# Two-layer modulated transformer trunk with two attention kinds and squared-ReLU MLPs

A Trainium2 kernel in raw Bass, and a series of changes to it. Each change is traced through the code, then its result is given.

The sync engine streams weight blocks into the four-slot `raw` ring and modulation tiles into the four-slot `ada_w` ring. For each of a block's eight sub-steps the scalar engine writes the rounded part into `w_hi`, the vector engine writes the remainder into `w_lo`, and the tensor engine multiplies hi and lo activations with them into one half of `pair`. Modulation vectors are built on the vector engine by accumulating `ada_w` tiles into the two halves of `acc`, which ones matmuls sum across partitions into `turn`. Attention units, transposes, norms and residuals run as hooks between sub-steps. Everything is ordered by counting semaphores such as `hi_ready`, `lo_ready`, `used`, `ada_added`, `t_full`, `t_free` and `bc_free`; `lo_ready` is seeded with 8 and `ada_added` with 4.

## The inputs

The reference program's inputs, by name, type and shape:

~~~text
x: float32 [1, 256, 2048]
c: float32 [1, 2048]
w_ada: float32 [2, 2048, 12288]
b_ada: float32 [2, 12288]
ln_mix_g: float32 [2, 2048]
ln_mix_b: float32 [2, 2048]
ln_mlp_g: float32 [2, 2048]
ln_mlp_b: float32 [2, 2048]
w_up: float32 [2, 2048, 8192]
w_down: float32 [2, 8192, 2048]
a_w_qkv: float32 [1, 2048, 6144]
a_w_o: float32 [1, 2048, 2048]
a_lambda_q1: float32 [1, 128]
a_lambda_k1: float32 [1, 128]
a_lambda_q2: float32 [1, 128]
a_lambda_k2: float32 [1, 128]
a_subln_g: float32 [1, 256]
b_w_qkv: float32 [1, 2048, 2560]
b_b_qkv: float32 [1, 2560]
b_sinks: float32 [1, 32]
b_w_o: float32 [1, 2048, 2048]
b_b_o: float32 [1, 2048]
~~~

## The kernel

This version passes the check below. Parts that the changes do not touch are left out, as marked.

~~~python
import math
from contextlib import ExitStack
import numpy as np
import concourse.bass as bass
from concourse import mybir
F32 = mybir.dt.float32
F32R = mybir.dt.float32r
BF16 = mybir.dt.bfloat16
ALU = mybir.AluOpType
ACT = mybir.ActivationFunctionType
AX_X = mybir.AxisListType.X
ds = bass.ds
P = 128
D = 2048
S = 256
NT = S // P
DEPTH = 2
KT = D // P
NC = 512
NCH = D // NC
SUB = 8
SPLITS = 4
RAW = 4
DFF = 4 * D
QUARTERS = DFF // D
HA, DHA = 8, 128
HB, DHB, KVB = 32, 64, 4
THETA = 10000.0
EPS = 1e-5
ALPHA = (2 * DEPTH) ** 0.25
LAM_INIT = 0.8 - 0.6 * math.exp(-0.3 * 0)
SCALE_A = DHA ** -0.5
SCALE_B = DHB ** -0.5
ADA_W = 1024
ADA_SLOTS = 4
MASKED = -1e30
T0_B = 1 + 2 + 16 + 4 * QUARTERS
CHUNKS = [(0, 0), (0, 1), (1, 0), (1, 1), (0, 2), (1, 2), (0, 3), (1, 3)]
HALF = 4
MOD = {(0, "a"): 0, (0, "m"): 2, (1, "a"): 4, (1, "m"): 6}
MLP_BLOCKS = 28
MLP_ADA = {1: [5], 2: [1, 5], 4: [1, 3, 5, 7], 5: [0, 1, 3, 5, 7], 6: [0, 1, 3, 5, 6, 7]}
ADA_A = {2: [0, 1], 4: [1, 3, 5, 7], 5: [0, 1, 2, 5, 6], 6: [0, 1, 2, 4, 6, 7], 7: [0, 1, 2, 4, 5, 6, 7],
         8: [0, 1, 2, 3, 4, 5, 6, 7]}
PIECES_A = [4, 5, 5, 7, 6, 7, 7, 6, 7, 7, 6, 7, 8, 7, 5, 2]
UNITS_A = 2 * HA
S_BASE = (UNITS_A, 0)
LEAD = (-4, -1, 2, 5)
UNIT_AT = {24 * (u // 4 + 1) + LEAD[u % 4]: u for u in range(UNITS_A)}
PAIRED = [(0, 0), (0, 1), (1, 0), (1, 1), (0, 2), (1, 2), (0, 3), (1, 3)]
PAIRED_SUB = [(j, n) for j in range(2) for n in range(4)] + [(0, 4), (0, 5), (1, 4), (1, 5), (0, 6), (1, 6), (0, 7), (1, 7)]
PAIRED_RAW = [(0, 0), (0, 1), (1, 0), (1, 1), (2, 0), (3, 0), (2, 1), (3, 1)]
UNITS_B = HB
UNIT_AT_B = {8 * (50 + i) + 3 + k: 8 * i + k for i in range(NCH) for k in range(8)}
PIECES_B = [4, 6, 3, 3, 3, 5, 6, 2, 0]
ADA_B = {0: [], 2: [0, 1], 3: [1, 5, 7], 4: [4, 5, 6, 7], 5: [1, 2, 5, 6, 7], 6: [0, 1, 2, 5, 6, 7]}
def mlp_pieces(i, halves):
    return (MLP_ADA[(i + 1) * 16 * halves // MLP_BLOCKS - i * 16 * halves // MLP_BLOCKS] if i < MLP_BLOCKS else [])
def mlp_sum(i, halves):
    return {-(-MLP_BLOCKS * (k + 1) // halves): k for k in range(halves)}.get(i)
class Count:
    def __init__(self):
        self.n = 0
    def at(self, plus=0, times=1, over=1):
        return ((self.n // over) + plus) * times
class State:
# ... lines 67 to 78 left out
def trunk(nc, x_in, c_in, w_ada, b_ada, ln_mix_g, ln_mix_b, ln_mlp_g, ln_mlp_b, w_up, w_down,
          a_w_qkv, a_w_o, a_lambda_q1, a_lambda_k1, a_lambda_q2, a_lambda_k2, a_subln_g,
          b_w_qkv, b_b_qkv, b_sinks, b_w_o, b_b_o, ident_in, mask_in, rope_a_in, rope_b_in, out):
    with ExitStack() as ctx:
        place = [-(-nc.sbuf_base // 32) * 32]
        def sb(name, shape, dt=F32, at=None):
            if at is None:
                at = place[0]
                place[0] += -(-int(np.prod(shape[1:])) * 4 // 32) * 32
            return nc.alloc_sbuf_tensor_at(name, shape, dt, offset=at)
        def sem(name):
            return ctx.enter_context(nc.semaphore(name))
        raw = sb("raw", [P, RAW, 4, NC])
        w_hi = sb("w_hi", [P, SPLITS, 2, NC], F32R)
        w_lo = sb("w_lo", [P, SPLITS, 2, NC], F32R)
        h_hi = sb("h_hi", [P, KT, S], F32R)
        h_lo = sb("h_lo", [P, KT, S], F32R)
        f_at = place[0]
        f_hi = sb("f_hi", [P, KT, S], F32R)
        f_lo = sb("f_lo", [P, KT, S], F32R)
        x = sb("x", [P, NT, D])
        y = sb("y", [P, NT, D])
        ada_w = sb("ada_w", [P, ADA_SLOTS, ADA_W])
        acc = sb("acc", [P, 2, ADA_W])
        gate = sb("gate", [P, D])
        bc = sb("bc", [P, 2, 2, NC])
        work = sb("work", [P, 3, NT, NC])
        ident = sb("ident", [P, P])
        ones = sb("ones", [P, P])
        mask32 = sb("mask32", [P, 2 * P + 1])
        mask = sb("mask", [P, 2 * P + 1], BF16)
        not_first = sb("not_first", [P, 1])
        ident16 = sb("ident16", [P, P], BF16)
# ... lines 112 to 128 left out
        R, RR, SQ = work[:, 0], work[:, 1], work[:, 2]
# ... lines 130 to 147 left out
        pair = ctx.enter_context(nc.psum_tensor("pair", [P, 2, NT, NC], F32))
        turn = ctx.enter_context(nc.psum_tensor("turn", [P, 2, 2 * NC], F32))
# ... lines 150 to 154 left out
        turned_b = turn[:, 1, 0:NC].rearrange("p (h k) -> p h k", h=2)
        values_b = turn[:, 1, NC:NC + 2 * P].rearrange("p (h q) -> p h q", h=2)
        def unit_b(u):
            i, pairs, odd, qt = u // 8, u // 4 % 2, u // 2 % 2, u % 2
            return i, 2 * pairs, slice(odd * DHB, (odd + 1) * DHB), qt, slice(qt * P, (qt + 1) * P)
        T = [turn[:, 0].rearrange("p (k s) -> p k s", s=S), turn[:, 1].rearrange("p (k s) -> p k s", s=S)]
        raw_arrived = [sem(f"raw_arrived{i}") for i in range(RAW)]
        hi_ready = sem("hi_ready")
        lo_ready = sem("lo_ready")
        used = sem("used")
        evacuated = sem("evacuated")
        ada_arrived = [sem(f"ada_arrived{i}") for i in range(ADA_SLOTS)]
        ada_added = sem("ada_added")
        t_full = [sem("t0_full"), sem("t1_full")]
        t_free = [sem("t0_free"), sem("t1_free")]
        roped = sem("roped")
        f_ready = sem("f_ready")
        h_hi_ready = sem("h_hi_ready")
        first_half = sem("first_half")
        last_arrived = sem("last_arrived")
        chunk_turned = sem("chunk_turned")
        chunk_scaled = sem("chunk_scaled")
        h_ready = sem("h_ready")
        xn_ready = sem("xn_ready")
        var_ready = sem("var_ready")
# ... lines 180 to 212 left out
        def chunk(tile):
            return tile.rearrange("p t n -> p (t n)").rearrange("p (k s) -> p k s", s=S)
        def wait(eng, s, value):
            if not (isinstance(value, int) and value <= 0):
                eng.wait_ge(s, value)
        def span(start, n):
            return slice(start, start + n)
        def w_rows(w, row, col):
            return w[span(row, 4 * P), span(col, NC)].rearrange("(k p) n -> p k n", p=P)
        def ada_src(layer, part, half, kt):
            col = part * D + half * ADA_W
            return w_ada[layer, kt * P:(kt + 1) * P, span(col, ADA_W)]
        block = ctx.enter_context(nc.Block())
        @block.sync
        def _(sp):
            st = State()
            def load_ada(src):
                a = st.ada
                wait(sp, ada_added, a.at(1))
                sp.dma_start(ada_w[:, a.n % ADA_SLOTS], src).then_inc(ada_arrived[a.n % ADA_SLOTS], 16)
                a.n += 1
            def load_block(src, ada=(), ada_of=None, after_pair=False):
                b = st.block
                for q in range(RAW):
                    sp.wait_ge(lo_ready, b.at(0, SUB) + 2 * q + 2 + (1 if after_pair and q == 2 else 0))
                    sp.dma_start(raw[:, q], src(q)).then_inc(raw_arrived[q], 16)
                    for n in ada:
                        if n // 2 == q:
                            load_ada(ada_of())
                b.n += 1
            def half_stream(layer, part, half):
                k = iter(range(KT))
                return lambda: ada_src(layer, part, half, next(k))
            sp.dma_start(ident[:], ident_in).then_inc(loads, 16)
            sp.dma_start(mask32[:], mask_in).then_inc(loads, 16)
            sp.dma_start(rope_a[:], rope_a_in.rearrange("(t p) c f -> p t c f", p=P)).then_inc(loads, 16)
            sp.dma_start(rope_b[:], rope_b_in.rearrange("(t p) c f -> p t c f", p=P)).then_inc(loads, 16)
            for i, v in enumerate((a_lambda_q1, a_lambda_k1, a_lambda_q2, a_lambda_k2)):
                sp.dma_start(SQ[:, 0, i * P:(i + 1) * P], v[0].partition_broadcast(P)).then_inc(loads, 16)
            sp.dma_start(sink[:], b_sinks[0].partition_broadcast(P)).then_inc(loads, 16)
            sp.wait_ge(cleared, 1)
            sp.dma_start(R[0:KT, 0, 0:P], c_in.rearrange("o (k p) -> (o k) p", p=P)).then_inc(vec_in, 16)
            sp.dma_start(R[32:34, 0, 0:P], a_subln_g.rearrange("o (k p) -> (o k) p", p=P)).then_inc(vec_in, 16)
            for i, v in enumerate((ln_mix_g, ln_mix_b, ln_mlp_g, ln_mlp_b)):
                sp.dma_start(R[32 * i:32 * i + 32, 0, P:2 * P],
                             v.rearrange("l (k p) -> (l k) p", p=P)).then_inc(vec_in, 16)
            for l in range(DEPTH):
                sp.dma_start(R[0:96, 0, (2 + l) * P:(3 + l) * P],
                             b_ada[l:l + 1].rearrange("o (k p) -> (o k) p", p=P)).then_inc(vec_in, 16)
            sp.dma_start(x[:], x_in.rearrange("o (t p) d -> p (o t) d", p=P)).then_inc(x_loaded, 16)
            for it in range(2):
                for half in range(2):
                    for kt in range(KT):
                        load_ada(ada_src(0, it, half, kt))
            def qkv_a(col):
                return lambda q: w_rows(a_w_qkv[0], q * 4 * P, col)
            tiles_a = iter([ada_src(0, part, half, kt) for part in (2, 3, 4) for half in range(2) for kt in range(KT)])
            def of_a():
                return next(tiles_a)
            for i in range(12):
                load_block(qkv_a(i % 3 * D + i // 3 * NC), ADA_A[PIECES_A[i]], of_a)
            def paired(w, i):
                def src(q):
                    j, r = PAIRED[4 * i + q]
                    return w_rows(w, r * 4 * P, j * NC)
                return src
# ... lines 279 to 282 left out
            def mlp(layer):
                def up(f, j):
                    col = f * D + j * NC
                    return lambda q: w_rows(w_up[layer], q * 4 * P, col)
                def down(f, j):
                    return lambda q: w_rows(w_down[layer], f * D + q * 4 * P, j * NC)
                load_block(up(0, 0))
                parts = [(1, 0), (1, 1), (1, 3), (1, 4), (0, 5)] if layer == 0 else [(1, 5)]
                tiles = iter([ada_src(l, part, half, kt) for l, part in parts for half in range(2) for kt in range(KT)])
                def of():
                    return next(tiles)
                for b in range(8 * QUARTERS - 1):
                    it, i = b // 8, b % 8
                    src = up(it, i + 1) if i < 3 else down(it, i - 3) if i < 7 else up(it + 1, 0)
                    load_block(src, mlp_pieces(b, 2 * len(parts)), of)
            mlp(0)
            tiles = iter([ada_src(1, 2, half, kt) for half in range(2) for kt in range(KT)])
            def of():
                return next(tiles)
# ... lines 302 to 309 left out
            for i in range(NT * NCH):
                t, j = i // NCH, i % NCH
                sp.wait_ge(x_affine, 3 * NCH + i + 1)
                sp.dma_start(out_v[:, t, j * NC:(j + 1) * NC], x[:, t, j * NC:(j + 1) * NC]).then_inc(stored, 16)
            sp.wait_ge(stored, 16 * NT * NCH)
        @block.scalar
        def _(act):
            st = State()
            def split_hi(n, order=None):
                b = st.block
                q, part = order[n] if order else (n // 2, n % 2)
# ... lines 321 to 324 left out
            def block_done(b):
                act.wait_ge(used, (b + 1) * SUB + SPLITS)
            def block_(before=None, later=None, n0=0, n1=SUB, hooks=None, beside=None, at=1, order=None):
                for n in range(n0, n1):
                    split_hi(n, order)
                    if before and n == at:
                        before(st.block.at(-1), (st.block.n - 1) % 2)
                    if beside:
                        beside(SUB * st.block.n + n)
                    if later and n == later[0]:
                        later[1]()
                    if hooks and n in hooks:
                        hooks[n]()
                if n1 == SUB:
                    st.block.n += 1
            def up_relu(b, pp):
                block_done(b)
                wait(act, t_full[0], st.t0.at())
                act.activation(R, pair[:, pp], ACT.Relu).then_inc(evacuated, 1)
            def up_square(j):
                def run():
                    act.wait_ge(t_full[0], st.t0.at(1))
                    wait(act, f_ready, st.up.at())
                    act.activation(SQ.rearrange("p t n -> p (t n)"), turn[:, 0], ACT.Square)
                    act.activation(f_hi[:, 4 * j:4 * j + 4], T[0], ACT.Square).then_inc(t_free[0], 1)
                    st.t0.n += 1
                    st.up.n += 1
                return run
            def turned_half(dst, t, scale):
                def run():
                    act.wait_ge(t_full[0], st.t0.at(1))
                    act.activation(dst[:, :, t * P:(t + 1) * P], T_a, ACT.Copy, scale=scale).then_inc(t_free[0], 1)
                    st.t0.n += 1
                return run
            def turned_pair(dst, b, t, scale):
                def run():
                    act.wait_ge(t_full[0], st.t0.at(1))
                    act.activation(dst[:, :, t * P:(t + 1) * P],
                                   pair[:, (b + 1) % 2, t].rearrange("p (k s) -> p k s", s=P), ACT.Copy,
                                   scale=scale).then_inc(t_free[0], 1)
                    st.t0.n += 1
                return run
# ... lines 367 to 373 left out
            def v_copy(b, pp):
                block_done(b)
                act.activation(v_a, pair[:, pp], ACT.Copy).then_inc(evacuated, 1)
            def load_bc(slot, *rows):
                wait(act, bc_free[slot], st.bc[slot])
                for i, (row, n) in enumerate(rows):
                    dst = bc[:, slot].rearrange("p a n -> p (a n)")[:, NC * i:NC * i + n]
                    act.dma_start(dst, row.partition_broadcast(P)).then_inc(bc_arrived[slot], 16)
                st.bc[slot] += 1
            def load_gate_bias(layer, part, half):
                col = part * D + half * ADA_W
                return lambda: load_bc(half, (b_ada[layer, col:col + ADA_W], ADA_W))
            def load_last_rows():
                act.wait_ge(ada_added, ADA_SLOTS + 12 * 2 * KT)
                for j in range(NCH):
                    for i, row in enumerate((ln_mlp_g[1], ln_mlp_b[1])):
# ... lines 390 to 395 left out
            def norm_first():
                def hi(j):
                    t = (st.t0, st.t1)[j % 2]
                    act.wait_ge(t_free[j % 2], t.at(1))
                    t.n += 1
                    act.activation(h_hi[:, 4 * j:4 * j + 4], chunk(work[:, 1 + j % 2]),
                                   ACT.Copy).then_inc(h_hi_ready, 1)
                for j in range(NCH):
                    hi(j)
# ... lines 405 to 441 left out
            act.activation(lam[:, 2:4], lam[:, 0:2], ACT.Exp).then_inc(silu_e, 1)
            act.wait_ge(t_full[0], 1)
            act.activation(cvec[:], turn[:, 0, 0:P], ACT.Copy)
            act.activation(lnvec[:].rearrange("p a l k -> p (a l k)"), turn[:, 0, P:2 * P], ACT.Copy)
# ... lines 446 to 452 left out
            def attend(m):
                def exps(u):
                    nk = (u % 2 + 1) * P
                    act.wait_ge(nb_ready, u + 1)
                    wait(act, a_ready, u)
                    for h in range(2):
                        last = act.activation(p_a[:, h, 0:nk], scores_a[:, h * 2 * P:h * 2 * P + nk], ACT.Exp,
# ... lines 460 to 462 left out
                def turned(u):
                    n = (u % 2 + 1) * P
                    act.wait_ge(slots["a0"][0], u + 1)
                    wait(act, slots["pv"][0], u)
                    act.activation(at_a[:, 0:n], turned_a[:, 0:n], ACT.Copy).then_inc(slots["a0"][1], 1)
                def square(u):
                    act.wait_ge(slots["pv"][0], u + 1)
                    wait(act, ssq_ready, u)
                    wait(act, orstd_ready, u - 1)
                    act.activation(junk, values_a, ACT.Square, scale=1 / 16,
                                   accum_out=small[:, u % 2, 4, 0:1]).then_inc(ssq_ready, 1)
                def normed(u):
                    act.wait_ge(orstd_ready, u + 1)
                    wait(act, slots["ot"][0], u)
                    act.activation(on_a, values_a, ACT.Copy,
                                   scale=small[:, u % 2, 7, 0:1]).then_inc(slots["pv"][1], 1)
# ... lines 479 to 504 left out
            def mlp(layer, site, base):
                norm(site, base)
                load_affine(0)()
                load_affine(1)()
                block_(n0=SPLITS, hooks={5: load_affine(2), 6: load_affine(3)})
                halves = (10, 2)[layer]
                for b in range(8 * QUARTERS - 1):
                    i = b % 8
                    hk = {}
                    for half in range(2):
                        if mlp_sum(b + 2, halves) == halves - 2 + half:
                            hk = {0: load_gate_bias(layer, 5, half)}
                    if layer == 1 and b == 8 * QUARTERS - 3:
                        hk = {0: load_last_rows}
                    block_(before=up_relu if i < 4 else None, later=(4, up_square(i)) if i < 4 else None, hooks=hk)
# ... lines 520 to 527 left out
            block_(n0=SPLITS, hooks={5: load_affine(2), 6: load_affine(3), 7: load_qkv_bias(4)})
            def load_gate_bias_b(half):
                col = 2 * D + half * ADA_W
                return lambda: load_bc(1, (b_ada[1, col:col + ADA_W], ADA_W))
            def load_out_bias(half):
                return lambda: load_bc(half, (b_b_o[0, half * ADA_W:(half + 1) * ADA_W], ADA_W))
            def attend_b(m):
                def exps(u):
                    width = (P + 1, S)[u % 2]
# ... lines 537 to 557 left out
                if m - 7 in UNIT_AT_B:
                    hi(UNIT_AT_B[m - 7])
            block_(hooks={4: load_qkv_bias(0), 5: v_place, 6: turned_pair(k_b, 49, 0, 1.0),
                          7: turned_pair(k_b, 49, 1, 1.0)})
            for i in range(1, 4):
                hk = {4: load_qkv_bias(i), 5: turned_pair(q_b[(i - 1) % 2], 49 + i, 0, SCALE_B),
                      6: turned_pair(q_b[(i - 1) % 2], 49 + i, 1, SCALE_B)}
                if i == 2:
                    hk[7] = load_gate_bias_b(0)
                block_(hooks=hk, beside=attend_b)
            block_(hooks={5: turned_pair(q_b[1], 53, 0, SCALE_B), 6: turned_pair(q_b[1], 53, 1, SCALE_B),
                          7: load_out_bias(0)}, beside=attend_b)
            block_(beside=attend_b, order=PAIRED_RAW)
            block_(hooks={3: load_gate_bias_b(1)}, beside=attend_b)
            block_(hooks={0: load_out_bias(1)})
            ln_rows["now"] = (ln_mix_g[1], ln_mix_b[1])
            mlp(1, 3, 68)
            for t in range(NT):
                act.wait_ge(nmr_ready, 6 + t + 1)
                for j in range(NCH):
                    xn(t, j)
        @block.vector
        def _(dve):
            st = State()
            def link(ins):
                st.steps += 1
                ins.then_inc(step, 1)
                dve.wait_ge(step, st.steps)
            def split_lo(n, order=None):
                q, part = order[n] if order else (n // 2, n % 2)
                dve.wait_ge(hi_ready, st.block.at(0, SUB) + n + 1)
                dve.tensor_tensor(w_lo[:, n % SPLITS], raw[:, q, 2 * part:2 * part + 2],
                                  w_hi[:, n % SPLITS].bitcast(F32), ALU.subtract).then_inc(lo_ready, 1)
            def ada_tile():
                a = st.ada
                kt, half, slot = a.n % KT, (a.n // KT) % 2, a.n % ADA_SLOTS
                dve.wait_ge(ada_arrived[slot], a.at(1, 16, over=ADA_SLOTS))
                if kt == 0:
                    ins = dve.tensor_scalar(acc[:, half], ada_w[:, slot], cvec[:, 0:1], None, ALU.mult)
                else:
                    dve.wait_ge(ada_added, a.at(ADA_SLOTS))
                    ins = dve.scalar_tensor_tensor(acc[:, half], ada_w[:, slot], cvec[:, kt:kt + 1],
                                                   acc[:, half], ALU.mult, ALU.add)
                ins.then_inc(ada_added, 1)
                a.n += 1
            def mod_out(layer, part, slot, half, at=1):
                def run():
                    dve.wait_ge(t_full[1], st.t1.at(1))
                    dve.tensor_tensor(mod[:, span(slot * KT + half * 8, 8)], turn[:, at, 0:8],
                                      bvec[:, span(layer * 6 * KT + part * KT + half * 8, 8)],
                                      ALU.add).then_inc(t_free[1], 1)
                    st.t1.n += 1
                return run
            def gate_part(half, k):
                def run():
                    if k == 0:
                        bc_wait(half, 1)
                    dve.wait_ge(t_full[1], st.t1.at(1))
                    dve.scalar_tensor_tensor(gate[:, half * ADA_W + k * NC:half * ADA_W + (k + 1) * NC],
                                             turn[:, 0, 0:NC], 1.0, bc[:, half, k], ALU.add,
                                             ALU.add).then_inc(t_free[1], 1)
                    st.t1.n += 1
                    if k == 1:
                        dve.wait_ge(t_free[1], st.t1.at())
                        dve.sem_inc(bc_free[half], 1)
                return run
            def gate_out(half, slot=None):
                def run():
                    sl = half if slot is None else slot
                    bc_wait(sl, 1)
                    dve.wait_ge(t_full[1], st.t1.at(1))
                    dve.scalar_tensor_tensor(gate[:, half * ADA_W:(half + 1) * ADA_W], turn[:, 1], 1.0,
                                             bc[:, sl].rearrange("p a n -> p (a n)"),
                                             ALU.add, ALU.add).then_inc(t_free[1], 1)
                    st.t1.n += 1
                    dve.wait_ge(t_free[1], st.t1.at())
                    dve.sem_inc(bc_free[sl], 1)
                return run
            def bc_wait(slot, rows):
                st.bc_units[slot] += 16 * rows
                dve.wait_ge(bc_arrived[slot], st.bc_units[slot])
            def block_done(b):
                dve.wait_ge(used, (b + 1) * SUB + SPLITS)
            def block_(before=None, later=None, n0=0, n1=SUB, ada=(), hooks=None, beside=None, at=2, order=None):
                for n in range(n0, n1):
                    split_lo(n, order)
                    if before and n == at:
                        before(st.block.at(-1), (st.block.n - 1) % 2)
                    if beside:
                        beside(SUB * st.block.n + n)
                    if later and n == 4:
                        later()
                    for m in ada:
                        if m == n:
                            ada_tile()
                    if hooks and n in hooks:
                        hooks[n]()
                if n1 == SUB:
                    st.block.n += 1
# ... lines 657 to 660 left out
            def up_lo(i):
                def run():
                    dve.wait_ge(t_free[0], st.t0.at(1))
                    dve.tensor_tensor(f_lo[:, 4 * i:4 * i + 4], chunk(SQ), f_hi[:, 4 * i:4 * i + 4].bitcast(F32),
                                      ALU.subtract).then_inc(f_ready, 1)
                    st.t0.n += 1
                return run
            def down_add(j):
                def run(b, pp):
                    block_done(b)
                    dve.wait_ge(evacuated, b - 5)
                    dve.tensor_tensor(cols(y, j), pair[:, pp], cols(y, j), ALU.add).then_inc(evacuated, 1)
                return run
            def residual(j):
# ... lines 675 to 679 left out
                def run(b, pp):
                    down_add(j)(b, pp)
                    dve.wait_ge(evacuated, b + 3)
                    link(dve.tensor_tensor(cols(y, j), cols(y, j), over_t(gate[:, j * NC:(j + 1) * NC]), ALU.mult))
                    dve.wait_ge(x_affine, st.affine)
                    residual(j)
                return run
            def out_a(j, done=None):
                def run(b, pp):
                    if done:
                        dve.wait_ge(used, done + SPLITS)
                    else:
                        block_done(b)
                    dve.tensor_tensor(cols(y, j), pair[:, pp], over_t(gate[:, j * NC:(j + 1) * NC]),
                                      ALU.mult).then_inc(evacuated, 1)
                    dve.wait_ge(evacuated, b + 3)
                    residual(j)
                return run
            def out_b_first(j, done=None):
                def run(b, pp):
                    if done:
                        dve.wait_ge(used, done + SPLITS)
                    else:
                        block_done(b)
                    if j % 2 == 0:
                        bc_wait(j // 2, 1)
                    dve.tensor_tensor(cols(y, j), pair[:, pp], over_t(bc[:, j // 2, j % 2]),
                                      ALU.add).then_inc(evacuated, 1)
                    dve.wait_ge(evacuated, b + 3)
                    if j % 2 == 1:
                        dve.sem_inc(bc_free[j // 2], 1)
# ... lines 711 to 716 left out
                def run(b, pp):
                    out_b_first(j)(b, pp)
                    out_b_second(j)
                return run
            J = NCH - 1
# ... lines 722 to 728 left out
            def known_mlp():
                dve.wait_ge(evacuated, st.block.at(-5))
                link(dve.tensor_tensor(cols(y, J), cols(y, J), over_t(gate[:, J * NC:]), ALU.mult))
                dve.wait_ge(x_affine, st.affine)
                link(dve.scalar_tensor_tensor(cols(x, J), cols(x, J), ALPHA, cols(y, J), ALU.mult, ALU.add))
            def tail(site, t):
# ... lines 735 to 743 left out
                else:
                    ins.then_inc(evacuated, 1)
                    dve.wait_ge(evacuated, b + 3)
                link(dve.tensor_tensor(x[at], x[at], y[at], ALU.add))
# ... lines 748 to 770 left out
            def qkv_bias(b, pp, turned):
                block_done(b)
                bc_wait(0, 1)
                dve.wait_ge(t_full[0], turned)
                dve.tensor_tensor(R_b, pair[:, pp], over_t(bc[:, 0, 0]), ALU.add).then_inc(evacuated, 1)
                dve.wait_ge(evacuated, b + 3)
                dve.sem_inc(bc_free[0], 1)
# ... lines 778 to 796 left out
            def rope_k(b, pp):
# ... lines 798 to 801 left out
                for a in range(2):
                    ins = dve.tensor_tensor(kk[:, :, :, a],
                                            R_b[:, :, 0:KVB * DHB].rearrange("p t (g e) -> p t g e", g=KVB),
                                            SQ_b[:, :, 0:KVB * DHB].rearrange("p t (g e) -> p t g e", g=KVB), ALU.add)
                ins.then_inc(kz_ready, 1)
            def norm_first():
                link(dve.tensor_scalar(s1[:], mod[:, KT:2 * KT], 1.0, None, ALU.add))
                shift = mod[:, 0:KT]
                def u(j):
                    t = (st.t0, st.t1)[j % 2]
                    dve.wait_ge(t_full[j % 2], t.at(1))
                    if j >= 2:
                        dve.wait_ge(h_ready, st.h + j - 1)
                    for i in range(4):
                        ins = dve.tensor_scalar(chunk(work[:, 1 + j % 2])[:, i], T[j % 2][:, i],
                                                s1[:, 4 * j + i:4 * j + i + 1], shift[:, 4 * j + i:4 * j + i + 1],
                                                ALU.mult, ALU.add)
                    ins.then_inc(t_free[j % 2], 1)
                    t.n += 1
                def lo(j):
                    dve.wait_ge(h_hi_ready, j + 1)
                    dve.tensor_tensor(h_lo[:, 4 * j:4 * j + 4], chunk(work[:, 1 + j % 2]),
                                      h_hi[:, 4 * j:4 * j + 4].bitcast(F32), ALU.subtract).then_inc(h_ready, 1)
                u(0)
                u(1)
                lo(0)
                u(2)
                lo(1)
                u(3)
                lo(2)
                lo(3)
                st.h += 4
            def coefficients(site, layer, g):
                k = 2 * site
                dve.wait_ge(t_free[1], st.t1.at())
                scale, shift = mod[:, (k + 1) * KT:(k + 2) * KT], mod[:, k * KT:(k + 1) * KT]
                link(dve.scalar_tensor_tensor(s1[:], scale, 1.0, lnvec[:, g, layer], ALU.add, ALU.mult))
# ... lines 839 to 862 left out
                def run():
                    bc_wait(j % 2, 2)
                    link(dve.tensor_tensor(cols(x, j), cols(x, j), over_t(bc[:, j % 2, 0]), ALU.mult))
                    dve.tensor_tensor(cols(x, j), cols(x, j), over_t(bc[:, j % 2, 1]), ALU.add).then_inc(x_affine, 1)
                    st.affine += 1
                    dve.wait_ge(x_affine, st.affine)
                    dve.sem_inc(bc_free[j % 2], 1)
                return run
            def affine_last(t, j):
# ... lines 872 to 874 left out
                link(dve.tensor_tensor(x[at], x[at], ada_w[:, j, 0:NC], ALU.mult))
                dve.tensor_tensor(x[at], x[at], ada_w[:, j, NC:2 * NC], ALU.add).then_inc(x_affine, 1)
            dve.sem_inc(lo_ready, SUB)
            dve.sem_inc(ada_added, ADA_SLOTS)
# ... lines 879 to 887 left out
            link(dve.tensor_copy(ident16[:], ident[:]))
            dve.wait_ge(silu_e, 1)
            e = RR[0:KT, 0, 0:P]
            link(dve.tensor_scalar(e, e, 1.0, None, ALU.add))
            link(dve.reciprocal(e, e))
            dve.tensor_tensor(R[0:KT, 0, 0:P], R[0:KT, 0, 0:P], e, ALU.mult).then_inc(silu_ready, 1)
            dve.wait_ge(silu_e, 2)
            link(dve.tensor_tensor(lam[:, 4:5], lam[:, 3:4], lam[:, 2:3], ALU.subtract))
            link(dve.tensor_scalar(lam[:, 4:5], lam[:, 4:5], LAM_INIT, None, ALU.subtract))
            dve.wait_ge(t_free[0], 1)
            st.t0.n += 1
            link(dve.tensor_scalar(gsub[:], cvec[:, 32:34], 1.0 - LAM_INIT, None, ALU.mult))
            for it in range(2):
                for half in range(2):
                    for kt in range(KT):
                        ada_tile()
                    mod_out(0, it, it, half)()
            dve.wait_ge(t_free[1], 4)
            block_(n1=2)
            norm_first()
            block_(n0=2, ada=[max(n, 2) for n in ADA_A[PIECES_A[0]]])
            def attend(m):
                def row_max(u):
                    nk = (u % 2 + 1) * P
                    dve.wait_ge(slots["s0"][0], u + 1)
                    dve.tensor_reduce(small[:, u % 2, 1, 0:2], scores_a.rearrange("p (h k) -> p h k", h=2)[:, :, 0:nk],
                                      AX_X, ALU.max, negate=True).then_inc(nb_ready, 1)
                def combine(u):
                    nk = (u % 2 + 1) * P
                    sm = small[:, u % 2]
                    dve.wait_ge(slots["s0"][1], u + 1)
                    wait(dve, slots["a0"][0], u)
                    wait(dve, orstd_ready, u - 1)
                    dve.scalar_tensor_tensor(sm[:, 3, 0:1], sm[:, 2, 0:1], EPS, sm[:, 2, 0:1], ALU.mult, ALU.mult)
                    link(dve.reciprocal(sm[:, 5, 1:2], sm[:, 2, 1:2]))
# ... lines 923 to 926 left out
                def lo(u):
                    j, qt = u // 2, u % 2
                    dve.wait_ge(oh_ready, u + 1)
                    for e in range(2):
                        at = (slice(None), 2 * j + e, slice(qt * P, (qt + 1) * P))
                        ins = dve.scalar_tensor_tensor(f_lo[at], turned_a[:, e * P:(e + 1) * P], gsub[:, e:e + 1],
                                                       f_hi[at].bitcast(F32), ALU.mult, ALU.subtract)
                    ins.then_inc(h_ready, 1)
                if m - 11 in UNIT_AT:
                    lo(UNIT_AT[m - 11])
# ... lines 937 to 970 left out
            block_(n0=HALF, ada=ADA_B[PIECES_B[0]], hooks={4 + j: affine(2, j) for j in range(4)})
            def attend_b(m):
                def row_max(u):
                    width = (P + 1, S)[u % 2]
                    dve.wait_ge(slots[f"s{u % 2}"][0], S_BASE[u % 2] + u // 2 + 1)
                    dve.tensor_reduce(small[:, u % 2, 1, 0:2], scores_b[u % 2][:, :, 0:width], AX_X, ALU.max,
                                      negate=True).then_inc(nb_ready, 1)
                def share(u):
                    nk = (u % 2 + 1) * P
# ... lines 980 to 1017 left out
        def _(pool):
            st = State()
            def link(ins):
                st.steps += 1
                ins.then_inc(pstep, 1)
                pool.wait_ge(pstep, st.steps)
            def power(out_, in_, s):
# ... lines 1025 to 1048 left out
        def _(pe):
# ... lines 1050 to 1081 left out
                def run():
                    pe.wait_ge(ada_added, st.ada.at(KT + ADA_SLOTS))
                    pe.wait_ge(t_free[1], st.t1.at())
                    pe.wait_ge(t_free[0], st.t0.at())
                    pe.matmul(turn[:, 0, 0:NC], ones[:], acc[:, half, k * NC:(k + 1) * NC],
                              start=True, stop=True).then_inc(t_full[1], 1)
                    st.t1.n += 1
                    if k == 1:
                        st.ada.n += KT
# ... lines 1091 to 1094 left out
            def turn_pair(src, t, is_ready):
                def run():
                    is_ready()
                    b = st.block.n
                    pe.wait_ge(evacuated, b + 2)
                    for k in range(4):
                        mm = pe.transpose(pair[:, (b + 1) % 2, t, k * P:(k + 1) * P], src[:, t, k * P:(k + 1) * P],
                                          ident[:])
                    mm.then_inc(t_full[0], 1)
                    st.t0.n += 1
                return run
            def turn_half(t):
                def run():
                    pe.wait_ge(roped, st.rope.at(1))
                    pe.wait_ge(t_free[0], st.t0.at())
                    pe.wait_ge(t_free[1], st.t1.at())
                    for k in range(4):
                        mm = pe.transpose(T_a[:, k], RR[:, t, k * P:(k + 1) * P], ident[:])
                    mm.then_inc(t_full[0], 1)
                    st.t0.n += 1
                    if t == 1:
                        st.rope.n += 1
                return run
            def block_(hi, lo, hooks=None, needs=None, n0=0, n1=SUB, beside=None):
                b = st.block
                pp = b.n % 2
                for n in range(n0, n1):
                    pe.wait_ge(lo_ready, b.at(0, SUB) + SUB + n + 1)
                    if n == 0:
                        pe.wait_ge(evacuated, b.at(1))
                    if needs and n in needs:
                        needs[n]()
                    for k in range(2):
                        kt = 2 * n + k
                        for t in range(NT):
                            o, at = pair[:, pp, t], slice(t * P, (t + 1) * P)
                            pe.matmul(o, hi[:, kt, at], w_hi[:, n % SPLITS, k], start=kt == 0, stop=False)
                            pe.matmul(o, hi[:, kt, at], w_lo[:, n % SPLITS, k], start=False, stop=False)
                            mm = pe.matmul(o, lo[:, kt, at], w_hi[:, n % SPLITS, k], start=False,
                                           stop=kt == KT - 1)
                    mm.then_inc(used, 1)
                    if beside:
                        beside(SUB * b.n + n)
                    if hooks and n in hooks:
                        hooks[n]()
                if n1 == SUB:
                    b.n += 1
# ... lines 1142 to 1198 left out
            def norm_first():
                for j in range(NCH):
                    turn_tile(j % 2, x[:, :, j * NC:(j + 1) * NC])
# ... lines 1202 to 1217 left out
            def attend(g):
# ... lines 1219 to 1237 left out
                def values(u):
                    qt, c = u % 2, u // 2 % 2 * 2 * P
                    pe.wait_ge(evacuated, 2 + 3 * (u // 4 + 1))
                    pe.wait_ge(slots["a0"][1], u + 1)
                    wait(pe, slots["pv"][1], u)
                    for k in range(qt + 1):
                        mm = pe.matmul(values_a, at_a[:, k * P:(k + 1) * P], v_a[:, k, c:c + 2 * P],
# ... lines 1245 to 1262 left out
            out_at += [0, 0]
            pe.wait_ge(t_free[1], st.t1.at())
            for i in range(1, 12):
                hooks = {2: turn_half(0), 3: turn_half(1)} if i % 3 else {}
# ... lines 1267 to 1270 left out
                block_(h_hi, h_lo, hooks=hooks, beside=attend)
            def block_pair(beside, hooks, need, at_start=None):
                b = st.block.n
                for s in range(2 * SUB):
                    j, n = PAIRED_SUB[s]
                    pe.wait_ge(lo_ready, SUB * (b + 1) + s + 1)
                    if n == 0:
                        pe.wait_ge(evacuated, b + 1 + j)
                        pe.wait_ge(t_free[0], st.t0.at())
                        pe.wait_ge(t_free[1], st.t1.at())
                    pe.wait_ge(h_ready, need(n))
                    for k in range(2):
# ... lines 1283 to 1318 left out
            block_first(2, 28)
            def attend_b(g):
                def scores(u):
                    i, k, rows, qt, q = unit_b(u)
                    x, nk = scores_b[qt], (qt + 1) * P
                    pe.wait_ge(t_free[0], st.t0.at())
                    wait(pe, slots[f"s{qt}"][1], S_BASE[qt] + u // 2)
                    first, width, col, lo_key = ((P, P + 1, P, 0), (0, S, 0, 1))[qt]
                    head = 8 * i + 2 * k + rows.start // DHB
# ... lines 1328 to 1352 left out
                if g - 3 in UNIT_AT_B:
                    values(UNIT_AT_B[g - 3])
                if g - 2 in UNIT_AT_B:
                    turn_e(UNIT_AT_B[g - 2])
                if g in UNIT_AT_B:
                    scores(UNIT_AT_B[g])
            def t_taken():
                pe.wait_ge(t_free[0], st.t0.at())
            def k_there():
                pe.wait_ge(kz_ready, 1)
            def q_there(i):
                return lambda: pe.wait_ge(roped, 8 + i + 1)
            kk_flat = kk.rearrange("p t g a e -> p t (g a e)")
            block_(h_hi, h_lo, hooks={2: turn_pair(kk_flat, 0, k_there), 3: turn_pair(kk_flat, 1, k_there)})
            for i in range(3):
                block_(h_hi, h_lo, needs={0: t_taken}, beside=attend_b,
                       hooks={1: turn_pair(R_b, 0, q_there(i)), 2: turn_pair(R_b, 1, q_there(i))})
            block_pair(attend_b, {1: turn_pair(R_b, 0, q_there(3)), 2: turn_pair(R_b, 1, q_there(3)), 14: gate_sum},
                       lambda n: 36 + 4 * n + 4)
            block_(f_hi, f_lo, hooks={2: gate_sum})
            block_tail(f_hi, f_lo)
            mlp(1, 3, 68)
_INS = ['x', 'c', 'w_ada', 'b_ada', 'ln_mix_g', 'ln_mix_b', 'ln_mlp_g', 'ln_mlp_b', 'w_up', 'w_down',
        'a_w_qkv', 'a_w_o', 'a_lambda_q1', 'a_lambda_k1', 'a_lambda_q2', 'a_lambda_k2', 'a_subln_g',
        'b_w_qkv', 'b_b_qkv', 'b_sinks', 'b_w_o', 'b_b_o']
# ... lines 1378 to 1388 left out
def kernel(**inputs):
# ... lines 1390 to 1393 left out
    for name in _INS:
        a = np.ascontiguousarray(inputs[name])
        arrays[f"in_{name}_dram"] = a
        args.append(nc.dram_tensor(f"in_{name}_dram", a.shape, mybir.dt.from_np(a.dtype), kind="ExternalInput").ap())
    for name, a in shape_constants().items():
        arrays[f"const_{name}_dram"] = a
        args.append(nc.dram_tensor(f"const_{name}_dram", a.shape, F32, kind="ExternalInput").ap())
    args.append(nc.dram_tensor("out_0_dram", (1, S, D), F32, kind="ExternalOutput").ap())
# ... lines 1402 to 1405 left out
~~~

## The check

Each version is built for the chip and then run in the instruction-level simulator with its race detector on. The run must end, and the outputs must be finite and agree with the reference within bounds. A version can fail by a data race (a PSUM bank conflict among them), a semaphore race, a deadlock, NaN or inf, wrong values, a read of memory that it has not written, or a refusal by the build. The simulator fills memory that was never written with NaN and refuses most reads of bytes that still belong to an earlier tile.

## Change 1, to the kernel above

~~~diff
--- before.py
+++ after.py
@@ -33,6 +33,8 @@
 SCALE_B = DHB ** -0.5
 ADA_W = 1024
 ADA_SLOTS = 4
+PRE = 4 * KT
+PRE_SLOTS = 8
 MASKED = -1e30
 T0_B = 1 + 2 + 16 + 4 * QUARTERS
 CHUNKS = [(0, 0), (0, 1), (1, 0), (1, 1), (0, 2), (1, 2), (0, 3), (1, 3)]
@@ -96,6 +98,7 @@
         f_at = place[0]
         f_hi = sb("f_hi", [P, KT, S], F32R)
         f_lo = sb("f_lo", [P, KT, S], F32R)
+        ada_pre = sb("ada_pre", [P, PRE_SLOTS, ADA_W], at=f_at)
         x = sb("x", [P, NT, D])
         y = sb("y", [P, NT, D])
         ada_w = sb("ada_w", [P, ADA_SLOTS, ADA_W])
@@ -164,6 +167,7 @@
         used = sem("used")
         evacuated = sem("evacuated")
         ada_arrived = [sem(f"ada_arrived{i}") for i in range(ADA_SLOTS)]
+        pre_arrived = [sem(f"pre_arrived{i}") for i in range(PRE_SLOTS)]
         ada_added = sem("ada_added")
         t_full = [sem("t0_full"), sem("t1_full")]
         t_free = [sem("t0_free"), sem("t1_free")]
@@ -228,8 +232,15 @@
             st = State()
             def load_ada(src):
                 a = st.ada
-                wait(sp, ada_added, a.at(1))
+                if a.n >= PRE + ADA_SLOTS:
+                    sp.wait_ge(ada_added, a.at(1))
                 sp.dma_start(ada_w[:, a.n % ADA_SLOTS], src).then_inc(ada_arrived[a.n % ADA_SLOTS], 16)
+                a.n += 1
+            def load_pre(src):
+                a = st.ada
+                if a.n >= PRE_SLOTS:
+                    sp.wait_ge(ada_added, a.at(1 - PRE_SLOTS + ADA_SLOTS))
+                sp.dma_start(ada_pre[:, a.n % PRE_SLOTS], src).then_inc(pre_arrived[a.n % PRE_SLOTS], 16)
                 a.n += 1
             def load_block(src, ada=(), ada_of=None, after_pair=False):
                 b = st.block
@@ -263,7 +274,7 @@
             for it in range(2):
                 for half in range(2):
                     for kt in range(KT):
-                        load_ada(ada_src(0, it, half, kt))
+                        load_pre(ada_src(0, it, half, kt))
             def qkv_a(col):
                 return lambda q: w_rows(a_w_qkv[0], q * 4 * P, col)
             tiles_a = iter([ada_src(0, part, half, kt) for part in (2, 3, 4) for half in range(2) for kt in range(KT)])
@@ -590,13 +601,18 @@
                                   w_hi[:, n % SPLITS].bitcast(F32), ALU.subtract).then_inc(lo_ready, 1)
             def ada_tile():
                 a = st.ada
-                kt, half, slot = a.n % KT, (a.n // KT) % 2, a.n % ADA_SLOTS
-                dve.wait_ge(ada_arrived[slot], a.at(1, 16, over=ADA_SLOTS))
+                kt, half = a.n % KT, (a.n // KT) % 2
+                if a.n < PRE:
+                    src = ada_pre[:, a.n % PRE_SLOTS]
+                    dve.wait_ge(pre_arrived[a.n % PRE_SLOTS], a.at(1, 16, over=PRE_SLOTS))
+                else:
+                    src = ada_w[:, a.n % ADA_SLOTS]
+                    dve.wait_ge(ada_arrived[a.n % ADA_SLOTS], a.at(1 - PRE // ADA_SLOTS, 16, over=ADA_SLOTS))
                 if kt == 0:
-                    ins = dve.tensor_scalar(acc[:, half], ada_w[:, slot], cvec[:, 0:1], None, ALU.mult)
+                    ins = dve.tensor_scalar(acc[:, half], src, cvec[:, 0:1], None, ALU.mult)
                 else:
                     dve.wait_ge(ada_added, a.at(ADA_SLOTS))
-                    ins = dve.scalar_tensor_tensor(acc[:, half], ada_w[:, slot], cvec[:, kt:kt + 1],
+                    ins = dve.scalar_tensor_tensor(acc[:, half], src, cvec[:, kt:kt + 1],
                                                    acc[:, half], ALU.mult, ALU.add)
                 ins.then_inc(ada_added, 1)
                 a.n += 1
@@ -897,11 +913,12 @@
             dve.wait_ge(t_free[0], 1)
             st.t0.n += 1
             link(dve.tensor_scalar(gsub[:], cvec[:, 32:34], 1.0 - LAM_INIT, None, ALU.mult))
-            for it in range(2):
-                for half in range(2):
-                    for kt in range(KT):
-                        ada_tile()
-                    mod_out(0, it, it, half)()
+            for i in range(4):
+                for kt in range(KT):
+                    ada_tile()
+                    if i and kt == 4:
+                        mod_out(0, (i - 1) // 2, (i - 1) // 2, (i - 1) % 2)()
+            mod_out(0, 1, 1, 1)()
             dve.wait_ge(t_free[1], 4)
             block_(n1=2)
             norm_first()
~~~

The first `PRE` modulation tiles now load into `ada_pre`, an eight-slot ring placed at `f_at` with its own `pre_arrived` semaphores, and each of the first three `mod_out` calls moves to after the fifth tile of the next group. Two things are to be checked: whether every `ada_pre` read ends before `f_hi` or `f_lo` is first written, and whether the shifted `ada_added` and arrival counts guard every slot reuse.

`f_hi` and `f_lo` hold 4096 floats each per partition, and the eight 1024-float slots of `ada_pre` cover exactly those 32 KiB. Tiles 0 to 63 read them in the vector program's opening loop. Block 0 then runs tiles 64 to 67, and tile 65 waits `dve.wait_ge(ada_added, a.at(ADA_SLOTS))` at 69: four seeded plus 65 finished tiles. `attend` starts after block 0, so every `nb_ready` from `row_max`, which the scalar `exps(u)` needs, lies behind that wait. The attention output, kept in `f_hi` with the remainder that `lo(u)` writes into `f_lo`, therefore follows the last `ada_pre` read.

From load 8 on, load n of `load_pre` waits for `ada_added` at n - 3, which is n - 7 finished tiles; the newest, tile n - 8, held that slot. `ada_tile` waits for (n // 8 + 1) * 16, the slot's full load count.

Loads 64 to 67 are the ring's first writes to the four `ada_w` slots. Load n from 68 on waits at n + 1, so tile n - 4 is finished. The arrival count (n // 4 - 15) * 16 is 16 at tile 64, that slot's first load. Every reuse is guarded. Each moved `mod_out` of a group g still waits for that group's sum before group g + 2 rewrites the same half of `acc`.

Verdict: it passes the check.

Result: the version passed the check.

## Change 2, on top of change 1

~~~diff
--- before.py
+++ after.py
@@ -913,12 +913,11 @@
             dve.wait_ge(t_free[0], 1)
             st.t0.n += 1
             link(dve.tensor_scalar(gsub[:], cvec[:, 32:34], 1.0 - LAM_INIT, None, ALU.mult))
-            for i in range(4):
-                for kt in range(KT):
-                    ada_tile()
-                    if i and kt == 4:
-                        mod_out(0, (i - 1) // 2, (i - 1) // 2, (i - 1) % 2)()
-            mod_out(0, 1, 1, 1)()
+            for it in range(2):
+                for half in range(2):
+                    for kt in range(KT):
+                        ada_tile()
+                    mod_out(0, it, it, half)()
             dve.wait_ge(t_free[1], 4)
             block_(n1=2)
             norm_first()
~~~

The vector program's opening loop again calls `mod_out` directly after each group of `KT` tiles, while the tiles still come through `ada_pre`. Two things are to be checked: whether each `mod_out` wait on `t_full[1]` can be met by tiles already added when the vector queue stops there, and whether the `load_pre` waits on `ada_added` still protect `ada_pre` slots without a circular wait.

After group g the vector queue has issued tiles 0 to 16 * (g + 1) - 1 and stops in `mod_out` until `t_full[1]` is g + 1. `ada_added` is seeded with 4, so these tiles bring it to 20, 36, 52 and 68 at the four stops. The sum that feeds `mod_out` is left out, but the first kernel has this same opening loop and passed with these four stops. The tensor engine's printed sum over `acc` waits `pe.wait_ge(ada_added, st.ada.at(KT + ADA_SLOTS))`, which would be 20 for the first group and 16 more for each following one. Its operands are `ones` and one `acc` half, complete with the group's sixteenth tile. No tile behind the stop is needed.

From load 8 on, load n of `load_pre` waits for `ada_added` at n - 3, which is n - 7 finished tiles. The newest of them, tile n - 8, was the last reader of that slot, so no unread slot is overwritten.

At the first stop a count of 20 admits loads up to 23, which fill all eight slots with tiles 16 to 23; load 24 waits for tile 16. `mod_out` waits on a sum, the sum on tiles 0 to 15, and those on loads 0 to 15, all issued. At 36 and 52 the last admitted loads are 39 and 55. The sync engine's wait never closes into a circle.

Verdict: it passes the check.

Result: the version passed the check.

## Change 3, to the kernel above

~~~diff
--- before.py
+++ after.py
@@ -567,8 +567,8 @@
                 block_(hooks=hk, beside=attend_b)
             block_(hooks={5: turned_pair(q_b[1], 53, 0, SCALE_B), 6: turned_pair(q_b[1], 53, 1, SCALE_B),
                           7: load_out_bias(0)}, beside=attend_b)
-            block_(beside=attend_b, order=PAIRED_RAW)
-            block_(hooks={3: load_gate_bias_b(1)}, beside=attend_b)
+            block_(hooks={3: load_gate_bias_b(1)}, beside=attend_b, order=PAIRED_RAW)
+            block_(beside=attend_b)
             block_(hooks={0: load_out_bias(1)})
             ln_rows["now"] = (ln_mix_g[1], ln_mix_b[1])
             mlp(1, 3, 68)
@@ -621,7 +621,7 @@
                         dve.wait_ge(t_free[1], st.t1.at())
                         dve.sem_inc(bc_free[half], 1)
                 return run
-            def gate_out(half, slot=None):
+            def gate_out(half, slot=None, src=None):
                 def run():
                     sl = half if slot is None else slot
                     bc_wait(sl, 1)
~~~

The scalar program's `load_gate_bias_b(1)` hook moves one block earlier, into the `PAIRED_RAW` block, and `gate_out` gains an argument `src` that its body does not use. Two things are to be checked: whether the `bc_free[1]` wait in `load_bc` can be met before the scalar engine issues that block's later `split_hi` calls, and whether slot 1 loads still match the vector program's `bc_wait` order.

`turned_pair(q_b[1], 53, 0, SCALE_B)` belongs to block 53, so the `PAIRED_RAW` block is 54. Its hook 3 runs after `split_hi(3)`, with 8 * 54 + 4 splits made. `load_bc(1, ...)` there waits until `bc_free[1]` reaches the number of earlier slot 1 loads, the newest being `load_gate_bias_b(0)` in block 51. `gate_out` frees that one only behind `dve.wait_ge(t_full[1], st.t1.at(1))`.

That sum is `14: gate_sum` in `block_pair`, which spans blocks 53 and 54, so 14 is a value of `s`. At that step the tensor engine waits for `lo_ready` at 8 * 54 + 15 = 447. With 8 seeded and four remainders of block 54 made, `lo_ready` is 444. The vector's `split_lo(4)` needs `hi_ready` at 8 * 54 + 5, and `split_hi(4)` stands behind the scalar's own wait. The scalar engine waits for `gate_out`, `gate_out` needs the sum through `t_full[1]`, the sum needs `split_lo(6)`, and that needs the scalar engine.

Slot 1 still loads gate half 0, gate half 1, then the output bias in block 56, and `src` is unused. The order matches, but the circle in block 54 never opens.

Verdict: it deadlocks.

Result: the version deadlocked.

~~~text
DeadlockException: Deadlock detected!
simulate(): machine quiescent with 20 timeline(s) still parked — deadlock:
  core 0 I-1253: parked on SemWait { wait: SyncWait { sync_type: semaphore, id: 112, ant_name: Some("ada_added"), wait_mode: sem_ge_imm, wait_value: Some(352), wait_reg: None }, receive_overhead_ns: 0 }
  core 0 I-16038: parked on SemWait { wait: SyncWait { sync_type: semaphore, id: 149, ant_name: Some("a0_free"), wait_mode: sem_ge_imm, wait_value: Some(44), wait_reg: None }, receive_overhead_ns: 12 }
  core 0 I-19984: parked on DeviceAcquire { device: Engine { engine: Pool, component: WAIT_STAGE }, role: OTHER, parts: DeviceParts { mask: 65535, mode: 0 } }
[cut]
~~~
